# A change to a kernel

A Trainium2 kernel in raw Bass. Each change is traced through the code before it is run; then its result is given, and at the end why.

## The inputs

From the reference program:

~~~python
D_MODEL = 1024
BATCH = 1
SEQ = 512
DEPTH = 2
CHUNK = 64
N_META = 16
N_A_LAYERS = DEPTH // 2
N_B_LAYERS = DEPTH - N_A_LAYERS
S5_GROUP = 16
S5_GROUPS = D_MODEL // S5_GROUP
S5_STATE = 64
S5_MIN_STEP = 1e-3
S5_MAX_STEP = 1e-1
N_HEADS = 16
N_KV_HEADS = 4
HEAD_DIM = 64
GQ = N_HEADS // N_KV_HEADS
WINDOW = 128
WINDOW_CHUNKS = WINDOW // CHUNK
FFN_DIM = 2816
CONV_WIDTH = 3
RMS_EPS = 1e-6
NEG_INF = -1e30
kernel_name = 'yoco_s5_swa_sink_convffn_meta'
_drawn_inputs = setup_inputs
def setup_inputs(seed: int = 0) -> dict:
    key = jax.random.key(seed)
    ks = jax.random.split(key, 24)
    nrm = jax.random.normal
    f32 = jnp.float32
    D, F, G, P, Hc = D_MODEL, FFN_DIM, S5_GROUPS, S5_STATE, S5_GROUP
    qd, kvd = N_HEADS * HEAD_DIM, 2 * N_KV_HEADS * HEAD_DIM
    n_idx = jnp.arange(P, dtype=f32)
    return {
        'x': nrm(ks[0], (BATCH, SEQ, D), f32),
        'meta': nrm(ks[1], (N_META, D), f32),
        's5_norm': 1.0 + 0.02 * nrm(ks[2], (N_A_LAYERS, D), f32),
        's5_lambda_re': -0.5 + 0.01 * nrm(ks[3], (N_A_LAYERS, G, P), f32),
        's5_lambda_im': math.pi * n_idx + 0.01 * nrm(ks[4], (N_A_LAYERS, G, P), f32),
        's5_log_step': jax.random.uniform(ks[5], (N_A_LAYERS, G), f32, math.log(S5_MIN_STEP), math.log(S5_MAX_STEP)),
        's5_b_re': nrm(ks[6], (N_A_LAYERS, G, P, Hc), f32) * (2 * Hc) ** -0.5,
        's5_b_im': nrm(ks[7], (N_A_LAYERS, G, P, Hc), f32) * (2 * Hc) ** -0.5,
        's5_c_re': nrm(ks[8], (N_A_LAYERS, G, Hc, P), f32) * (2 * P) ** -0.5,
        's5_c_im': nrm(ks[9], (N_A_LAYERS, G, Hc, P), f32) * (2 * P) ** -0.5,
        's5_d': nrm(ks[10], (N_A_LAYERS, D), f32),
        's5_w_glu': nrm(ks[11], (N_A_LAYERS, D, 2 * D), f32) * D ** -0.5,
        'kv_norm': 1.0 + 0.02 * nrm(ks[12], (D,), f32),
        'w_kv': nrm(ks[13], (D, kvd), f32) * D ** -0.5,
        'attn_norm': 1.0 + 0.02 * nrm(ks[14], (N_B_LAYERS, D), f32),
        'w_q': nrm(ks[15], (N_B_LAYERS, D, qd), f32) * D ** -0.5,
        'sinks': 0.5 * nrm(ks[16], (N_B_LAYERS, N_HEADS), f32),
        'w_o': nrm(ks[17], (N_B_LAYERS, qd, D), f32) * qd ** -0.5,
        'ffn_norm': 1.0 + 0.02 * nrm(ks[18], (DEPTH, D), f32),
        'ffn_w_up': nrm(ks[19], (DEPTH, D, 2 * F), f32) * D ** -0.5,
        'ffn_conv': nrm(ks[20], (DEPTH, CONV_WIDTH, 2 * F), f32) * CONV_WIDTH ** -0.5,
        'ffn_w_down': nrm(ks[21], (DEPTH, F, D), f32) * F ** -0.5,
        'final_norm': 1.0 + 0.02 * nrm(ks[22], (D,), f32),
    }
def setup_inputs(seed=0):
    import zlib
    import numpy as np
    out = dict(_drawn_inputs(seed))
    spreads = {}
    factors = {'s5_norm': 5.671,
     's5_lambda_re': 8.0,
     's5_b_re': 2.898,
     's5_b_im': 2.92,
     's5_c_re': 2.888,
     's5_c_im': 2.876,
     'kv_norm': 8.0,
     'attn_norm': 8.0,
     'sinks': 4.288,
     'ffn_norm': 2.784,
     'final_norm': 2.825}
    for name, (base, spread) in spreads.items():
        noise = np.random.default_rng([zlib.crc32(name.encode()), seed]).standard_normal(out[name].shape)
        drawn = base * np.exp(spread * noise) if base else spread * noise
        out[name] = __import__('jax').numpy.asarray(drawn.astype(out[name].dtype))
    for name, factor in factors.items():
        out[name] = (out[name] * factor).astype(out[name].dtype)
    return out
~~~

## The kernel

This version passes the check below. Parts that the changes do not touch are left out, as marked.

~~~python
from contextlib import ExitStack
import numpy as np
import concourse.bass as bass
from concourse import mybir
F32 = mybir.dt.float32
F32R = mybir.dt.float32r
I32 = mybir.dt.int32
ACT = mybir.ActivationFunctionType
ALU = mybir.AluOpType
AX = mybir.AxisListType
P = 128
D = 1024
SEQ = 512
META = 16
L = SEQ + META
HALF = L // 2
KD = D // P
# ... lines 18 to 20 left out
G, S, HC = 64, 64, 16
T = 8
NC = L // T
PAIRS = G // 2
# ... lines 25 to 30 left out
CH = 64
NCH = SEQ // CH
NQ = NCH + 1
BAND = 2 * CH
KEYS = BAND + META
HD = 64
HEADS = 16
KVH = 4
HP = HEADS // 2
CONV = 3
LIVE = (META - (CONV - 1)) // 4 * 4
# ... lines 42 to 44 left out
Q_LEAD = META - LIVE
# ... lines 46 to 48 left out
GRP = 3
# ... lines 50 to 53 left out
KC = KD // 2
# ... lines 55 to 67 left out
        self.eng, self.sem, self.base, self.moving, self.k = eng, sem, 0, None, 0
# ... lines 69 to 79 left out
    def link(self, ins):
        self.did(ins)
        self.sync()
# ... lines 83 to 88 left out
def trunk(nc, x, meta, s5_norm, s5_lambda_re, s5_lambda_im, s5_log_step, s5_b_re, s5_b_im, s5_c_re, s5_c_im,
# ... lines 90 to 99 left out
        def put(self, name, cols, dtype=F32):
            assert self.col + cols <= self.end, (name, self.col + cols - self.end)
            t = at(name, self.col, cols, dtype)
            self.col += (cols + 7) // 8 * 8
            return t
    W_RAW, W_SPL = KF * P, 2 * KF * P
# ... lines 106 to 108 left out
    Z_SPL = Z_RAW + W_RAW
    Z_A = Z_SPL + W_SPL
    Z_B = Z_A + 2 * KD * L
    Z_C = Z_B + 2 * KF * L
    C_COLS = last - first - Z_C
    z = Zone(Z_K, Z_H - Z_K)
    ident = z.put("ident", P)
# ... lines 116 to 123 stand in the diff
    G_KV, G_ATT, G_FIN = 1, 2, 4
    cw = conv_w[:].rearrange("p (l t m) -> p l t m", l=2, t=3)
    h = at("h", Z_H, KD * L)[:].rearrange("p (k n) -> p k n", k=KD)
# ... lines 127 to 133 left out
    Z_X = Z_A + 2 * KF * L
    za = Zone(Z_A, 2 * KD * L)
    xg_hi = tiles(za.put("xg_hi", KD * L, F32R), KD)
    xg_lo = tiles(za.put("xg_lo", KD * L, F32R), KD)
    za = Zone(Z_X, 2 * KD * L)
# ... lines 139 to 146 left out
    def column(t, m):
        return t[:, m:m + 1] if isinstance(m, int) else t[:, bass.ds(m, 1)]
    za = Zone(Z_A, 2 * KD * L)
# ... lines 150 to 162 left out
    Z_TOEP = Z_B + G * NC + 2 * PAIRS * (T + 1) * HC
    xn = at("xn", Z_TOEP, G * TH)[:].rearrange("p (g t h) -> p g t h", g=G, t=T)
    xt = at("xt", Z_TOEP, 4 * D)
    xt_meta = at("xt_meta", Z_B + G * NC + PAIRS * (T + 1) * HC, D)
    zc = Zone(Z_C, C_COLS)
    phase = zc.put("phase", PAIRS * 3 * NV)[:].rearrange("p (q r c) -> p q r c", q=PAIRS, r=3)
    after = lambda r: phase[:, :, r, MID_C + 1:NV]
    before = lambda r: phase[:, :, r, 0:MID_C][:, :, ::-1]
# ... lines 171 to 201 left out
    sinkrow = at("sinkrow", Z_SPL + W_RAW + 2048 + 4 * P, HEADS)
# ... lines 203 to 206 left out
    kern_scratch = nc.dram_tensor("kern_scratch", (8, 8, HC, 2 * TH - HC), F32, kind="Internal").ap()
# ... lines 208 to 214 left out
    rinv8 = zc.put("rinv8", L)
# ... lines 216 to 220 left out
    dist = zc.put("dist", NQ * KEYS)[:].rearrange("p (n j) -> p n j", n=NQ)
    vcur = zc.put("vcur", NCH * HD)[:].rearrange("p (n d) -> p n d", n=NCH)
    zc = Zone(Z_C + 3 * L + 2 * L, 2 * L + 2 * L)
    mneg = tiles(zc.put("mneg", 2 * NQ), 2)
    den = tiles(zc.put("den", 2 * NQ), 2)
    esnk = tiles(zc.put("esnk", 2 * NQ), 2)
    rden = tiles(zc.put("rden", 2 * NQ), 2)
    dint = zc.put("dint", KEYS * NQ, I32)
    zb = Zone(Z_A, 2 * KF * L)
    xq_hi = tiles(zb.put("xq_hi", KD * L, F32R), KD)
    xq_lo = tiles(zb.put("xq_lo", KD * L, F32R), KD)
    ao_hi = tiles(zb.put("ao_hi", KD * L, F32R), KD)
    ao_lo = tiles(zb.put("ao_lo", KD * L, F32R), KD)
# ... lines 234 to 240 stand in the diff
    pt = za.put("pt", NQ * P)[:].rearrange("p (n q) -> p n q", n=NQ)
    ptm = za.put("ptm", GRP * P)[:].rearrange("p (t q) -> p t q", t=GRP)
    vmet = za.put("vmet", GRP * HD)[:].rearrange("p (n d) -> p n d", n=GRP)
    za = Zone(Z_X, 2 * KD * L)
    otok = za.put("otok", 4 * D)[:].rearrange("p (n c) -> p n c", n=4)
# ... lines 246 to 252 left out
    with ctx:
        sem = lambda name: ctx.enter_context(nc.semaphore(name))
        slot = [ctx.enter_context(nc.psum_tensor(f"slot{n}", [P, 2, 512], F32)) for n in range(4)]
        acc_of = lambda n: slot[n][:, :, 0:HALF]
        halves = lambda ap: ap.rearrange("p (a n) -> p a n", a=2)
        live_of = lambda n: slot[n][:, :, 0:(L - LIVE) // 2]
        real_of = lambda n: slot[n][:, :, 0:SEQ // 2]
        ubuf_of = lambda q: slot[2 + q][:, :, :].rearrange("p a n -> p (a n)")
# ... lines 261 to 268 stand in the diff
        C_COPIED, ROWS_COPIED, CONV_COPIED, U_COPIED = 2, 3, 4, 5
        angles_ready, sincos_ready, lpow_ready, args_ready, turns_ready, ssq5_ready, rst5_ready, xn_ready = (
            sem(n) for n in ("angles_ready", "sincos_ready", "lpow_ready", "args_ready", "turns_ready", "ssq5_ready",
                             "rst5_ready", "xn_ready"))
        bbar_ready, bpad_zero, bpad_ready, rhot_ready = (
            sem(n) for n in ("bbar_ready", "bpad_zero", "bpad_ready", "rhot_ready"))
        cpow_ready, win_dve, win_pool, skip_ready, kern_ready = (
            sem(n) for n in ("cpow_ready", "win_dve", "win_pool", "skip_ready",
                             "kern_ready"))
        bank_full, v_full, z_ready, gy_ready = (sem(n) for n in ("bank_full", "v_full_s5", "z_ready", "gy_ready"))
        win_copied = sem("win_copied")
        toep_in = [sem(f"toep_in{n}") for n in range(8)]
        kern_out = [sem(f"kern_out{n}") for n in range(2)]
        gy_out = [sem(f"gy_out{n}") for n in range(4)]
        gy_in = [sem(f"gy_in{n}") for n in range(4)]
        h_full, glu_x_hi, glu_x_lo = (sem(n) for n in ("h_full", "glu_x_hi", "glu_x_lo"))
        h_copied = [sem(f"h_copied{n}") for n in range(2)]
        glu_sig, glu_mul = sem("glu_sig"), sem("glu_mul")
        RES = ("glu", "dn0", "o", "dn1")
        h_done, sq_done, acc_zero, acc_done, x_hi_done, x_lo_done = (
            {p: sem(f"{n}_{p}") for p in RES} for n in ("h_done", "sq_done", "acc_zero", "acc_done", "x_hi_done",
                                                        "x_lo_done"))
        stat_full, stat_read, rinv_ready = (
            {p: sem(f"{n}_{p}") for p in ("glu", "dn0", "o")} for n in ("stat_full", "stat_read", "rinv_ready"))
        UPS = ("up0", "up1")
        up_evicted, tap_done, conv_gate, silu_done, act_done, act_hi_done, act_lo_done = (
            {p: sem(f"{n}_{p}") for p in UPS} for n in ("up_evicted", "tap_done", "conv_gate", "silu_done", "act_done",
                                                        "act_hi_done", "act_lo_done"))
        dint_set, dist_abs, dist_set, pads_zero = (sem(n) for n in ("dint_set", "dist_abs", "dist_set", "pads_zero"))
        kv_evicted, vt_full, v_copied, k_written, v_written, k_in, v_in = (
            sem(n) for n in ("kv_evicted", "vt_full", "v_copied", "k_written", "v_written", "k_in", "v_in"))
        xq_hi_done, xq_lo_done, q_evicted, scores_done, m_ready, exp_done, rden_ready, p_ready = (
            sem(n) for n in ("xq_hi_done", "xq_lo_done", "q_evicted", "scores_done", "m_ready", "exp_done",
                             "rden_ready", "p_ready"))
        pt_full, pt_copied, pv_done, ao_hi_done, ao_lo_done = (
            sem(n) for n in ("pt_full", "pt_copied", "pv_done", "ao_hi_done", "ao_lo_done"))
        hg_done, ot_full, ot_copied, fin_full, fin_rms, fin_rinv, scaled_act, scaled_dve, written = (
            sem(n) for n in ("hg_done", "ot_full", "ot_copied", "fin_full", "fin_rms", "fin_rinv", "scaled_act",
                             "scaled_dve", "written"))
        block = ctx.enter_context(nc.Block())
        flat = lambda n: slot[n][:, :, :].rearrange("p a n -> p (a n)")
        PAR = [slot[2][:, 1, n * PAIRS:(n + 1) * PAIRS] for n in range(3)]
# ... lines 311 to 317 stand in the diff
        bank_of, at_bank = {}, 0
        for name in banks:
            if name[0] == "y" and name[-1] == "a" and at_bank % 2:
# ... lines 321 to 339 left out
        def kernel_rows(eng, b):
            for t in range(T):
                src = kern_scratch[b].rearrange("g h c -> h g c")
                eng.dma_start(toep[t * HC:(t + 1) * HC, 8 * b:8 * (b + 1), :],
                              src[:, :, (T - 1 - t) * HC:(2 * T - 1 - t) * HC]).then_inc(toep_in[b], 16)
# ... lines 345 to 349 left out
        def _(sp):
            dma = sp.dma_start
            dma(lrow[0:PAIRS, :], s5_lambda_re[0].rearrange("(q t) s -> q (t s)", t=2)).then_inc(par_in, 16)
            dma(irow[0:PAIRS, :], s5_lambda_im[0].rearrange("(q t) s -> q (t s)", t=2)).then_inc(par_in, 16)
            dma(lst[0:PAIRS, :], s5_log_step[0].rearrange("(q t) -> q t", t=2)).then_inc(par_in, 16)
            for r, c in enumerate((s5_c_re, s5_c_im)):
                dma(craw[r].rearrange("p e s -> p (e s)"),
                    c[0].rearrange("g h s -> (g h) s").rearrange("(p e) s -> p (e s)", e=KD)).then_inc(c_in, 16)
            dma(xc[0:2, :], meta.rearrange("(c t) d -> c (t d)", t=T)).then_inc(x_in[0], 16)
            def input_in(n):
                cols = slice(n * T // 4 * D, (n + 1) * T // 4 * D)
                dma(xc[2:NC, cols], x[0].rearrange("(c t) d -> c (t d)", t=T)[:, cols]).then_inc(x_in[n // 2], 16)
            input_in(0)
            input_in(1)
            for r, b in enumerate((s5_b_re, s5_b_im)):
                dma(brow[r][0:PAIRS].rearrange("p s h -> p (s h)"), b[0].rearrange("(q t) s h -> q (t s h)", t=2)
                    ).then_inc(b_in, 16)
            input_in(2)
            input_in(3)
            sp.wait_ge(x_in[1], 32)
            dma(crow[0:4 * KF, :].rearrange("q (r p) -> q r p", r=3),
                ffn_conv.rearrange("l t (m p) -> (l t m) p", p=P).rearrange("(r q) p -> q r p", r=3)
                ).then_inc(crow_in, 16)
            dma(sinkrow[:, :], sinks[0].partition_broadcast(P)).then_inc(crow_in, 16)
            def load(buf, src, nk, split):
                if split is not None:
                    sp.wait_ge(hi_done, split)
                    sp.wait_ge(lo_done, split)
                dma(buffer_of(raw_all, buf, nk).rearrange("p (k c) -> p k c", k=nk), src).then_inc(raw_landed[buf], 16)
            def half(w, n, col):
                return w[:, n * KC:(n + 1) * KC, bass.ds(col, P)]
            for n in range(4):
                load(n, half(glu_v, n % 2, n // 2 * D), KC, None)
            def kernel_in(b):
                sp.wait_ge(kern_out[b % 2], 16 * (b // 2 + 1))
                kernel_rows(sp, b)
# ... lines 386 to 406 stand in the diff
                    for n in range(4):
                        split = sp.snap(i * 4 + (base + n - 3))
                        load(n, half(w, n % 2, cols[n // 2]), KC, split)
            def down(w, base):
                with sp.Fori(0, KD) as i:
                    col = sp.snap(i * P)
                    for n in range(4):
                        split = sp.snap(i * 4 + (base + n - 3))
# ... lines 415 to 427 left out
            for a in range(2):
                sp.wait_ge(kv_evicted, a + 1)
                dma(k_scratch[2 * a:2 * a + 2].rearrange("t d n -> (t d) n"), kvt[:, a, :]).then_inc(k_written, 16)
            def k_load(j, scored):
                kj = k_scratch[bass.ds(j, 1)].rearrange("a d n -> (a d) n") if not isinstance(j, int) else k_scratch[j]
                if scored is not None:
                    sp.wait_ge(scores_done, scored)
                for half in range(2):
                    rows = slice(half * CH, (half + 1) * CH)
                    dma(kcur[rows, 1:NCH, 0:CH],
                        kj[:, META:L - CH].rearrange("d (n f) -> d n f", f=CH)).then_inc(k_in, 16)
                    dma(kcur[rows, 0:NCH, CH:BAND],
                        kj[:, META:L].rearrange("d (n f) -> d n f", f=CH)).then_inc(k_in, 16)
                    dma(kcur[rows, :, BAND:KEYS],
                        kj[:, None, 0:META].to_broadcast([HD, NQ, META])).then_inc(k_in, 16)
# ... lines 443 to 476 left out
        def _(act):
# ... lines 478 to 493 left out
            def gelu_in(k):
                act.wait_ge(gy_out[k % 4], 16 * (k // 4 + 1))
                gelu_rows(act, k, range(SP_ROWS, 8))
            def kernel_out(b):
                act.wait_ge(kern_ready, b + 1)
                act.dma_start(kern_scratch[b].rearrange("g h c -> (g h) c"), kern[b % 2][:, :]
                              ).then_inc(kern_out[b % 2], 16)
            act.dma_start(g5row[0:2, :].rearrange("p (q h) -> p q h", h=HC),
                          s5_norm[0].rearrange("(q t h) -> t q h", t=2, h=HC)).then_inc(g5_in, 16)
            for n, g in enumerate((ffn_norm[0], kv_norm, attn_norm[0], ffn_norm[1], final_norm, s5_norm[0], s5_d[0])):
                act.dma_start(grow[n * KD:(n + 1) * KD, :], g.rearrange("(k p) -> k p", p=P)).then_inc(rows_in, 16)
# ... lines 505 to 508 left out
            run(pm["c"][:, :], pm["c"][:, :], ACT.Copy, scale=-2.0, bias=1.0).then_inc(sincos_ready, 1)
            def output_factors():
                act.wait_ge(first_full, C_FULL)
                for r in range(2):
                    run(cpow[r][:, :, 0, :], slot[1][:, r, :].rearrange("p (q h) -> p q h", q=PAIRS), ACT.Copy,
                        scale=(1.0, -1.0)[r]).then_inc(first_copied, 1)
                act.wait_ge(first_full, ROWS_FULL)
                run(gains[:, :], ROWS[:, 0:7 * KD], ACT.Copy).then_inc(first_copied, 1)
            def conv_rows():
                act.wait_ge(first_full, CONV_FULL)
                run(conv_w[:, :], ROWS[:, 7 * KD:7 * KD + 12 * KF], ACT.Copy).then_inc(first_copied, 1)
            def sink_rows():
# ... lines 521 to 527 stand in the diff
                if t == T // 2:
                    act.wait_ge(x_in[1], 32)
                if t >= 2:
                    chain.wait(chain.value() - 1)
                chain.did(run(junk[0:NC, (t % 2) * D:(t % 2 + 1) * D], xc[0:NC, t * D:(t + 1) * D], ACT.Square,
                              accum_out=ssq5[0:NC, t:t + 1]))
            def input_copy(b):
                act.wait_ge(first_full, U_FULL + b)
                run(u5[:, 8 * b:8 * (b + 1), :].rearrange("p (a g) c -> p a (g c)", a=2),
                    slot[b % 2][:, :, 0:4 * NC], ACT.Copy).then_inc(first_copied, 1)
            def input_map(b):
                for r in range(2):
                    name = f"w{b}{'ab'[r]}"
                    bank_wait(act, name)
                    run(win[b][:, r].rearrange("p q s -> p (q s)"), in_bank(name), ACT.Copy).then_inc(win_copied, 1)
            def kernels(b):
                if b == 0:
                    act.wait_ge(consts_set, 4)
                if b >= 2:
                    act.wait_ge(kern_out[b % 2], 16 * (b // 2))
                name = f"g{b}"
                bank_wait(act, name)
                run(kern[b % 2][:, TH - HC:], in_bank(name)[:, 0:TH], ACT.Copy).then_inc(kern_ready, 1)
            def padded_b():
                act.wait_ge(bpad_zero, 1)
                act.wait_ge(bbar_ready, 1)
                for g2 in range(2):
                    part = slice(g2 * S, (g2 + 1) * S)
                    ins = run(bpad_all[part, :, :, g2, :], bbar_all[part], ACT.Copy)
                ins.then_inc(bpad_ready, 1)
            def turns(step):
                if step == 0:
                    act.wait_ge(args_ready, 1)
                    run(after(1), after(2), ACT.Sin, scale=-TURN)
                    chain.link(run(after(0), after(2), ACT.Sin, scale=0.5 * TURN))
                elif step == 1:
                    chain.link(run(after(0), after(0), ACT.Square))
                    chain.link(run(after(0), after(0), ACT.Copy, scale=-2.0, bias=1.0))
            def mirror(half):
                q16 = slice(half * PAIRS // 2, (half + 1) * PAIRS // 2)
                run(before(0)[:, q16], after(0)[:, q16], ACT.Copy)
                run(before(1)[:, q16], after(1)[:, q16], ACT.Copy, scale=-1.0)
                run(before(2)[:, q16], after(1)[:, q16], ACT.Copy)
                run(after(2)[:, q16], after(1)[:, q16], ACT.Copy, scale=-1.0).then_inc(turns_ready, 1)
# ... lines 572 to 581 left out
            def glu_operand(k):
                act.wait_ge(gy_in[k % 4], 16 * 8 * (k // 4 + 1))
                act.wait_ge(v_full, 5 + (k * L + L - 1) // (8 * P) if k < 7 else 8)
                run(xg_hi[:, k, :], x_raw[:, k, :], ACT.Copy).then_inc(glu_x_hi, 1)
            def stream(k):
                act.wait_ge(h_full, k + 1)
                run(h[:, k, 0:META + 2 * P], slot[2 + k % 2][:, 0, 0:META + 2 * P], ACT.Copy)
                run(h[:, k, META + 2 * P:L], slot[2 + k % 2][:, 1, 0:2 * P], ACT.Copy).then_inc(h_copied[k % 2], 1)
            act.wait_ge(consts_set, 1)
# ... lines 591 to 596 left out
            run(ssq5[0:NC, :], ssq5[0:NC, :], ACT.Sqrt, scale=1.0 / D, bias=eps[0:NC, :]).then_inc(ssq5_ready, 1)
            conv_rows()
            act.wait_ge(rst5_ready, 1)
            for t in range(T):
                run(xn[0:NC, :, t, :], xc[0:NC, t * D:(t + 1) * D].rearrange("c (g h) -> c g h", g=G), ACT.Copy,
                    scale=rst5[0:NC, t:t + 1]).then_inc(xn_ready, 1)
            act.wait_ge(xn_ready, T)
            input_map(0)
            input_copy(0)
            input_copy(1)
            padded_b()
            kernels(0)
            input_map(1)
# ... lines 610 to 636 stand in the diff
                gelu(b)
# ... lines 638 to 645 stand in the diff
                        if n == 2:
                            act.wait_ge(win_pool, 8 - POOL_MAPS)
                            act.wait_ge(win_dve, POOL_MAPS)
                        run(buffer_of(w_hi_all, n, KC), buffer_of(raw_all, n, KC), ACT.Copy).then_inc(hi_done, 1)
                if b >= 1:
                    gelu_in(b - 1)
                if b >= 3:
                    glu_operand(b - 3)
            gelu_in(7)
# ... lines 655 to 658 left out
            def residual(p, m, par, g):
# ... lines 660 to 662 left out
                run(sq[:, par, :], tile_of(h, m), ACT.Square).then_inc(sq_done[p], 1)
# ... lines 664 to 667 left out
            def rms(p):
                act.wait_ge(stat_full[p], 1)
                run(halves(rinv[:, :]), acc_of(3), ACT.Sqrt, scale=1.0 / D, bias=eps[:, :]).then_inc(stat_read[p], 1)
            def gate(m, par):
# ... lines 672 to 674 left out
                run(halves(sig[:, par, :]), acc_of(2 * par + 1), ACT.Sigmoid).then_inc(glu_sig, 1)
# ... lines 676 to 750 left out
            def out_copy(m, par):
                act.wait_ge(ot_full, m + 1)
                o = otok[:, :, m * P:(m + 1) * P] if isinstance(m, int) else otok[:, :, bass.ds(act.snap(m * P), P)]
                run(o, slot[2 + par][:, 0, :].rearrange("p (n c) -> p n c", n=4), ACT.Copy).then_inc(ot_copied, 1)
            def attention():
                rms("dn0")
                for k in range(KD):
                    if k % 2 == 0:
                        split_at(S_KV, 0, 4 + k // 2, KC)
                    run(xq_hi[:, k, :], h[:, k, :], ACT.Copy, scale=gain(G_ATT)[:, k:k + 1]).then_inc(xq_hi_done, 1)
# ... lines 761 to 763 left out
                run(vtok[:, 0:4, :].rearrange("p n (a c) -> p a n c", a=2),
                    slot[2][:, :, :].rearrange("p a (n c) -> p a n c", n=4), ACT.Copy).then_inc(v_copied, 1)
                run(vtok[0:META, 4, :], slot[3][0:META, 0, 0:2 * P], ACT.Copy).then_inc(v_copied, 1)
                def heads(j, hp, par):
                    for t in range(GRP):
                        three = slice(GRP * t, GRP * (t + 1))
# ... lines 770 to 776 stand in the diff
                    for n in range(2):
                        split_at(S_Q, j, 4 + 2 * par + n, KC)
                    act.wait_ge(pv_done, hp + 1)
                    run(tile_of(ao_hi, hp, META, L), slot[2][:, 1, :], ACT.Copy)
                    run(tile_of(ao_hi, hp, 0, META), slot[3][:, 0, 0:META], ACT.Copy).then_inc(ao_hi_done, 1)
# ... lines 782 to 805 left out
            run(rinv[:, 0:4], slot[3][:, 1, 0:4], ACT.Sqrt, scale=1.0 / D, bias=eps[:, :]).then_inc(fin_rms, 1)
            act.wait_ge(fin_rinv, 1)
            for n in (0, 2):
                run(otok[:, n, :], otok[:, n, :], ACT.Copy, scale=rinv[:, n:n + 1]).then_inc(scaled_act, 1)
        @block.tensor
        def _(pe):
            mm, tr = nc.tensor.matmul, nc.tensor.transpose
# ... lines 813 to 858 left out
            def input_map(b):
                pe.wait_ge(*((win_dve, b + 1) if b < POOL_MAPS else (win_pool, b + 1 - POOL_MAPS)))
                if b == 0:
                    pe.wait_ge(first_copied, CONV_COPIED)
                for r in range(2):
                    ps = begin_bank(f"w{b}{'ab'[r]}")
                    for q in range(4):
                        ins = tr(ps[:, q * P:(q + 1) * P], win_t[:, b % 2, r, q].rearrange("p t h -> p (t h)"),
                                 ident[:, :])
                    ins.then_inc(bank_full, 1)
# ... lines 869 to 883 left out
            def kernels(b):
                pe.wait_ge(skip_ready, 1)
                pe.wait_ge(bpad_ready, 1)
                pe.wait_ge(cpow_ready, b + 1)
                ps = begin_bank(f"g{b}")
                rows = lambda n: slice(n * 2 * HC, (n + 1) * 2 * HC)
                for r in range(2):
                    for n in range(4):
                        mm(ps[rows(n), 0:TH], bpad[r][:, 4 * b + n].rearrange("p g h -> p (g h)"),
                           cpow[r][:, 4 * b + n, 0:T, :].rearrange("p k h -> p (k h)"), start=r == 0, stop=False)
                for n in range(4):
                    ins = mm(ps[rows(n), 0:HC], ident[:, rows(n)], skip[:, b, :], start=False, stop=True)
                ins.then_inc(bank_full, 1)
            def outputs(k):
# ... lines 898 to 900 left out
                for n in range(4):
# ... lines 902 to 906 left out
                    for r in range(2):
                        for x in range(2):
                            part = slice(x * S, (x + 1) * S)
# ... lines 910 to 914 left out
            def stream(k):
# ... lines 916 to 923 left out
                tr(ps[:, 0, 0:META], xt_meta[0:META, k * P:(k + 1) * P], ident[0:META, 0:META])
                for n in range(4):
                    col = (META, META + P, 0, P)[n]
                    ins = tr(ps[:, n // 2, col:col + P], xt[:, n * D + k * P:n * D + (k + 1) * P], ident[:, :])
                ins.then_inc(h_full, 1)
            input_map(0)
            inputs(0)
            inputs(1)
            kernels(0)
            input_map(1)
# ... lines 934 to 948 stand in the diff
            additions(2)
            outputs(0)
            kernels(4)
            additions(3)
            outputs(1)
            kernels(5)
# ... lines 955 to 967 stand in the diff
            outputs(7)
            def slab(s, chunks, buf, dst, x_hi, x_lo, ready=None, part=None, tokens=ALL_TOKENS, used=(1,) * 4):
                nk = sum(chunks)
                start, stop = part or (0, nk)
# ... lines 972 to 993 left out
            def statistics(p):
                pe.wait_ge(acc_done[p], KD)
                for half in range(2):
                    ins = mm(slot[3][:, half, 0:HALF], ones[:, :], acc[:, half * HALF:(half + 1) * HALF],
# ... lines 998 to 1002 left out
            def glu_pair(m, e):
                def column(q, part=None, used=(1, 1)):
                    slab(m * 4 + (S_GLU + 2 * q), (KC, KC), 2 * q, 2 * e + q, xg_hi, xg_lo,
                         ready=glu_ready if isinstance(m, int) and m == 0 and q == 0 else None, part=part, used=used)
# ... lines 1007 to 1015 stand in the diff
                        pe.wait_ge(h_copied[q], KD // 2)
                    elif q == 0:
# ... lines 1018 to 1025 stand in the diff
                for e in range(2):
                    glu_pair(pe.snap(i * 2 + e), e)
            def up(p, base, before, slot_free, tokens):
                def tile(m):
# ... lines 1030 to 1063 left out
            def attention():
# ... lines 1065 to 1073 left out
                def q_slab(hp, e, first=False, part=None):
# ... lines 1075 to 1079 left out
                    elif part is None or part[0] == 0:
                        pe.wait_ge(q_evicted, hp)
# ... lines 1082 to 1089 left out
                    ins = tr(slot[3][0:META, 0, a * P:(a + 1) * P], kvt[:, 2 + a, 0:META], ident[:, :])
                ins.then_inc(vt_full, 1)
                pe.wait_ge(v_copied, 2)
                bank = [slot[1][:, 0, :], slot[1][:, 1, :], slot[2][:, 0, :]]
# ... lines 1094 to 1105 stand in the diff
                        pe.wait_ge(q_evicted, HP)
                        pe.wait_ge(ao_hi_done, HP - 1)
                        pe.wait_ge(ao_lo_done, HP - 1)
                        slab(S_O, (KC, KC), 0, 0, ao_hi, ao_lo, tokens=LIVE_TOKENS, part=(0, HP - 1))
                    def transposes(t):
                        pe.wait_ge(p_ready, hp * GRP + (t + 1))
                        for n in range(GRP):
                            tr(bank[t][:, n * P:(n + 1) * P], prob[:, e, GRP * t + n, 0:BAND], ident[:, :])
                        tr(bank[t][0:GRP * META, GRP * P:(GRP + 1) * P], probm[:, e, GRP * t:GRP * (t + 1), :].rearrange("p n j -> p (n j)"),
                           ident[:, :]).then_inc(pt_full, 1)
                    def product(t):
                        pe.wait_ge(pt_copied, hp * GRP + (t + 1))
                        for n in range(GRP):
# ... lines 1119 to 1128 stand in the diff
                    transposes(1)
                    if ahead:
                        q_slab(hp + 1, 1 - e, part=(Q_PART, KD))
                    transposes(2)
                    if not peeled or hp >= 1:
                        pe.wait_ge(ao_lo_done, hp)
# ... lines 1135 to 1137 left out
                    if ahead:
                        pe.wait_ge(q_evicted, hp + 2)
# ... lines 1140 to 1151 left out
                def o_tile(m, e):
                    if isinstance(m, int) and m == 0:
                        pe.wait_ge(ao_hi_done, HP)
                        pe.wait_ge(ao_lo_done, HP)
                    elif isinstance(m, int) and m == 1:
                        pe.wait_ge(pt_copied, GRP * HP)
                    else:
                        pe.wait_ge(h_done["o"], m - 1)
                    slab(m * 2 + S_O, (KC, KC), 2 * e, e, ao_hi, ao_lo, tokens=LIVE_TOKENS,
                         part=(HP - 1, HP) if isinstance(m, int) and m == 0 else None)
# ... lines 1162 to 1194 left out
        def _(dve):
            chain = Chain(dve, dve_chain)
            tt, ts, stt = nc.vector.tensor_tensor, nc.vector.tensor_scalar, nc.vector.scalar_tensor_tensor
# ... lines 1198 to 1203 left out
            def exp_small(o, src, v, n, f, q, whole):
# ... lines 1205 to 1215 left out
                link(stt(o, q, 1.0, whole.bitcast(F32), ALU.add, ALU.mult))
            def cmul(o, a, b, tmp):
# ... lines 1218 to 1221 left out
                chain.sync()
                tt(o[0], o[0], tmp[0], ALU.subtract)
                chain.did(tt(o[1], o[1], tmp[1], ALU.add))
# ... lines 1225 to 1232 stand in the diff
            dve.wait_ge(first_full, PAR_FULL)
            copy(a["li"], PAR[1])
            ts(a["lr"], PAR[0], -1e-4, None, ALU.min)
# ... lines 1236 to 1238 left out
            ts(a["n"], a["th"], float(1 / (2 * np.pi)), MAGIC, ALU.mult, ALU.add)
            link(ts(a["m"], a["th"], float(8 / (2 * np.pi)), MAGIC, ALU.mult, ALU.add))
            ts(a["n"], a["n"], MAGIC, None, ALU.subtract)
# ... lines 1242 to 1247 left out
            ts(a["a"], a["a"], -PI_IN, PI_IN, ALU.max, ALU.min).then_inc(angles_ready, 1)
# ... lines 1249 to 1432 left out
            def attention():
                inverse_rms("dn0", scaled=True)
                dve.wait_ge(rinv_ready["dn0"], 2)
                for q in range(4):
                    dve.wait_ge(slab_used, S_KV + 2 * q + 2)
                    tt(halves(kvt[:, q, :]), acc_of(q), halves(rinv[:, :]), ALU.mult).then_inc(kv_evicted, 1)
                    for k in range(2 * q, 2 * q + 2):
                        dve.wait_ge(xq_hi_done, k + 1)
                        stt(xq_lo[:, k, :], h[:, k, :], gain(G_ATT)[:, k:k + 1], f32(xq_hi[:, k, :]),
                            ALU.mult, ALU.subtract).then_inc(xq_lo_done, 1)
                dve.wait_ge(dist_set, 1)
                bank = [slot[1][:, 0, :], slot[1][:, 1, :], slot[2][:, 0, :]]
                def q_out(hp, e):
# ... lines 1446 to 1467 stand in the diff
                        dve.wait_ge(exp_done, hp * GRP + (t + 1))
                        link(tt(rden[:, e, three], den[:, e, three], esnk[:, e, three], ALU.add))
                        nc.vector.reciprocal(rden[:, e, three], rden[:, e, three]).then_inc(rden_ready, 1)
# ... lines 1471 to 1476 left out
                    for t in range(GRP):
                        if ahead and t == GRP - 1:
                            q_out(hp + 1 if isinstance(hp, int) else dve.snap(hp + 1), 1 - e)
                        three = slice(GRP * t, GRP * (t + 1))
                        dve.wait_ge(pt_full, hp * GRP + (t + 1))
                        if t == 0 and (not isinstance(hp, int) or hp >= 1):
                            dve.wait_ge(pv_done, hp)
# ... lines 1484 to 1486 left out
                    dve.wait_ge(ao_hi_done, hp + 1)
# ... lines 1488 to 1522 left out
        def _(pool):
            chain = Chain(pool, pool_chain)
            link = chain.link
            tt, ts, memset = nc.gpsimd.tensor_tensor, nc.gpsimd.tensor_scalar, nc.gpsimd.memset
# ... lines 1527 to 1545 left out
            tt(same[:, :], same[:, :], blocks[:, 7], ALU.add).then_inc(consts_set, 1)
# ... lines 1547 to 1552 left out
            def output_maps(b):
                q4 = slice(4 * b, 4 * b + 4)
                c0 = [cpow[r][:, q4, 0, None, :].to_broadcast([P, 4, T, HC]) for r in range(2)]
                lp = [lpow[r][:, 1:T + 1, q4].rearrange("p k q -> p q k")[:, :, :, None].to_broadcast([P, 4, T, HC])
                      for r in range(2)]
                o = [cpow[r][:, q4, 1:T + 1, :] for r in range(2)]
                tmp = ptmp[:, :].rearrange("p (q k h) -> p q k h", q=4, k=T)
                tt(o[0], c0[0], lp[0], ALU.mult)
                link(tt(tmp, c0[1], lp[1], ALU.mult))
                tt(o[1], c0[1], lp[0], ALU.mult)
                link(tt(o[0], o[0], tmp, ALU.add))
                link(tt(tmp, c0[0], lp[1], ALU.mult))
                tt(o[1], o[1], tmp, ALU.subtract).then_inc(cpow_ready, 1)
                pool.wait_ge(cpow_ready, b + 1)
            def input_maps(b):
                bank_wait(pool, f"w{b - 2}b")
                lp = [lpow[r][:, T - 1::-1, 4 * b:4 * b + 4].rearrange("p t q -> p q t")[:, :, :, None]
                      .to_broadcast([P, 4, T, HC]) for r in range(2)]
                bb = [bbar[r][:, 4 * b:4 * b + 4, None, :].to_broadcast([P, 4, T, HC]) for r in range(2)]
                o = [win_t[:, b % 2, r] for r in range(2)]
                tmp = ptmp[:, :].rearrange("p (q t h) -> p q t h", q=4, t=T)
                tt(o[0], lp[0], bb[0], ALU.mult)
                link(tt(tmp, lp[1], bb[1], ALU.mult))
                tt(o[1], lp[0], bb[1], ALU.mult)
                link(tt(o[0], o[0], tmp, ALU.subtract))
                link(tt(tmp, lp[1], bb[0], ALU.mult))
                tt(o[1], o[1], tmp, ALU.add).then_inc(win_pool, 1)
# ... lines 1580 to 1589 stand in the diff
                pool.wait_ge(hi_done, s + 1)
                tt(buffer_of(w_lo_all, buf, nk), buffer_of(raw_all, buf, nk), f32(buffer_of(w_hi_all, buf, nk)),
                   ALU.subtract).then_inc(lo_done, 1)
            def add_square(p, m, par):
# ... lines 1594 to 1598 left out
                tt(acc[:, :], acc[:, :], sq[:, par, :], ALU.add).then_inc(acc_done[p], 1)
# ... lines 1600 to 1637 left out
            def distances(half):
# ... lines 1639 to 1642 left out
                part, io = slice(half * CH, (half + 1) * CH), nc.gpsimd.iota
# ... lines 1644 to 1663 left out
            def attention():
# ... lines 1665 to 1680 left out
                def heads(hp, e):
                    for t in range(GRP):
                        three = slice(GRP * t, GRP * (t + 1))
# ... lines 1684 to 1730 left out
~~~

## The check

Each version is built for the chip and then run in the instruction-level simulator with its race detector on. The run must end, and the outputs must be finite and agree with the reference within bounds. A version can fail by a data race, a semaphore race, a deadlock, NaN or inf, wrong values, a read of memory that it has not written, or a refusal by the build. The simulator fills memory that was never written with NaN and refuses most reads of bytes that still belong to an earlier tile.

## Change 1, to the kernel above

~~~diff
--- before.py
+++ after.py
@@ -116,8 +116,8 @@
     ones = z.put("ones", P)
     gains = z.put("gains", 7 * KD)
     conv_w = z.put("conv_w", 2 * 3 * 2 * KF)
-    negslope = z.put("negslope", HP)
-    sink = z.put("sink", HP)
+    negslope = z.put("negslope", 2 * HP)
+    sink = z.put("sink", 2 * HP)
     eps = z.put("eps", 1)
     gain = lambda g: gains[:, g * KD:(g + 1) * KD]
     G_FFN = [0, 3]
@@ -234,7 +234,9 @@
     kvt = tiles(zb.put("kvt", 4 * L), 4)
     vtok = zb.put("vtok", 5 * 2 * P)[:].rearrange("p (n c) -> p n c", n=5)
     za = Zone(Z_X, 2 * KD * L)
-    qt = za.put("qt", 2 * NQ * P)[:].rearrange("p (e n x f) -> p e n x f", e=2, n=NQ, x=2)
+    SWAP = (0, 1, 0)
+    of_group = lambda t, g: t[:, SWAP[g] * HP:(SWAP[g] + 1) * HP]
+    qt = za.put("qt", 2 * NQ * CH)[:].rearrange("p (e n f) -> p e n f", e=2, n=NQ)
     kcur = za.put("kcur", NQ * KEYS)[:].rearrange("p (n j) -> p n j", n=NQ)
     prob = za.put("prob", 2 * NQ * KEYS)[:].rearrange("p (b n j) -> p b n j", b=2, n=NQ)
     probm = za.put("probm", 2 * NQ * META)[:].rearrange("p (b n j) -> p b n j", b=2, n=NQ)
@@ -261,8 +263,8 @@
         raw_landed = [sem(f"raw_landed{b}") for b in range(NB)]
         hi_done, lo_done, slab_used = sem("hi_done"), sem("lo_done"), sem("slab_used")
         act_chain, dve_chain, pool_chain = sem("act_chain"), sem("dve_chain"), sem("pool_chain")
-        consts_set, par_in, rows_in, crow_in, b_in, c_in, g5_in, xt_in = (
-            sem(n) for n in ("consts_set", "par_in", "rows_in", "crow_in", "b_in", "c_in", "g5_in", "xt_in"))
+        consts_set, par_in, rows_in, crow_in, b_in, c_in, g5_in = (
+            sem(n) for n in ("consts_set", "par_in", "rows_in", "crow_in", "b_in", "c_in", "g5_in"))
         x_in = [sem(f"x_in{n}") for n in range(2)]
         first_full, first_copied = sem("first_full"), sem("first_copied")
         PAR_FULL, GAIN_FULL, C_FULL, ROWS_FULL, B_FULL, CONV_FULL, U_FULL = range(1, 8)
@@ -311,7 +313,7 @@
         ROWS = slot[2][:, 1, P:512]
         GAIN = slot[2][:, 0, :].rearrange("p (q h) -> p q h", q=PAIRS)
         B_RAW = [slot[3][:, r, :].rearrange("p (h q) -> p q h", q=PAIRS) for r in range(2)]
-        ORDER = "w0 g0 w1 w2 w3 g1 w4 g2 w5 g3 y0 g4 y1 g5 y2 g6 y3 g7 w6 y4 w7 y5 y6 y7"
+        ORDER = "w0 g0 w1 w2 w3 g1 w4 g2 w5 g3 y0 g4 y1 g5 y2 g6 w6 y3 g7 w7 y4 y5 y6 y7"
         banks = []
         for step in ORDER.split():
             banks += [step] if step[0] == "g" else [step + "a", step + "b"]
@@ -386,21 +388,28 @@
             def gelu_in(k):
                 sp.wait_ge(gy_out[k % 4], 16 * (k // 4 + 1))
                 gelu_rows(sp, k, range(SP_ROWS))
-            def stream_in(n):
-                dma(xt[:, n * D:(n + 1) * D], x[0, n * P:(n + 1) * P, :]).then_inc(xt_in, 16)
+            def stream_in(k):
+                dma(xt[:, :].rearrange("p (n d) -> p n d", n=4)[:, :, k * P:(k + 1) * P],
+                    x[0].rearrange("(n p) d -> p n d", p=P)[:, :, k * P:(k + 1) * P]).then_inc(x_in[k // 4], 16)
+            for b in range(4):
+                sp.wait_ge(first_full, U_FULL + b)
+                kernel_in(b)
             sp.wait_ge(first_full, U_FULL + 7)
-            for b in range(4):
-                kernel_in(b)
             for b in range(4, 8):
                 gelu_in(b - 4)
                 kernel_in(b)
-            for k in range(4, 7):
+            for k in range(4, 6):
                 gelu_in(k)
             bank_wait(sp, "y3b")
-            dma(xt_meta[0:META, :], meta).then_inc(xt_in, 16)
-            for n in range(4):
-                stream_in(n)
+            dma(xt_meta[0:META, :], meta).then_inc(x_in[0], 16)
+            stream_in(0)
+            stream_in(1)
+            gelu_in(6)
+            stream_in(2)
+            stream_in(3)
             gelu_in(7)
+            for k in range(4, KD):
+                stream_in(k)
             def two_streams(w, start, turns, other, base):
                 with sp.Fori(start, turns) as i:
                     cols = [sp.snap(i * P + c) for c in (0, other)]
@@ -521,7 +530,9 @@
                 act.wait_ge(crow_in, 32)
                 for half in range(2):
                     part = slice(half * CH, (half + 1) * CH)
-                    run(sink[part, :], sinkrow[part, :].rearrange("p (a b) -> p a b", b=2)[:, :, half], ACT.Copy)
+                    for other in range(2):
+                        run(sink[part, other * HP:(other + 1) * HP],
+                            sinkrow[part, :].rearrange("p (a b) -> p a b", b=2)[:, :, half ^ other], ACT.Copy)
             def squares(t):
                 if t == 0:
                     act.wait_ge(x_in[0], 48)
@@ -610,27 +621,27 @@
             kernel_out(0)
             input_copy(2)
             input_copy(3)
+            turns(0)
             input_map(2)
-            turns(0)
-            input_map(3)
-            kernels(1)
             input_copy(4)
-            kernel_out(1)
             input_copy(5)
             turns(1)
+            input_map(3)
             input_copy(6)
             input_copy(7)
             mirror(0)
-            input_map(4)
             act.wait_ge(first_full, B_FULL)
             decay(0, 8)
+            kernels(1)
+            kernel_out(1)
+            input_map(4)
             kernels(2)
+            kernel_out(2)
             input_map(5)
-            kernel_out(2)
             kernels(3)
-            mirror(1)
             kernel_out(3)
             decay(8, PAIRS)
+            mirror(1)
             sink_rows()
             run(ssq5[:, 0:1], eps[:, :], ACT.Gelu_apprx_tanh)
             for b in range(8):
@@ -638,8 +649,8 @@
                 if b < 4:
                     kernels(b + 4)
                     kernel_out(b + 4)
-                if b in (3, 4):
-                    input_map(b + 3)
+                if b in (2, 3):
+                    input_map(b + 4)
                 if b == 4:
                     for n in range(NB):
                         act.wait_ge(raw_landed[n], 16)
@@ -770,7 +781,7 @@
                         act.wait_ge(m_ready, hp * GRP + (t + 1))
                         for n in range(GRP * t, GRP * (t + 1)):
                             if n == GRP * t + 1:
-                                run(esnk[:, par, three], mneg[:, par, three], ACT.Exp, bias=column(sink, hp))
+                                run(esnk[:, par, three], mneg[:, par, three], ACT.Exp, bias=column(of_group(sink, t), hp))
                             ins = run(prob[:, par, n, :], prob[:, par, n, :], ACT.Exp, bias=mneg[:, par, n:n + 1],
                                       accum_out=den[:, par, n:n + 1])
                         ins.then_inc(exp_done, 1)
@@ -934,15 +945,15 @@
             inputs(2)
             inputs(3)
             input_map(2)
-            input_map(3)
             inputs(4)
             inputs(5)
-            kernels(1)
+            input_map(3)
             inputs(6)
             inputs(7)
-            input_map(4)
             additions(0)
             additions(1)
+            kernels(1)
+            input_map(4)
             kernels(2)
             input_map(5)
             kernels(3)
@@ -955,13 +966,13 @@
             additions(4)
             outputs(2)
             kernels(6)
+            input_map(6)
             additions(5)
             outputs(3)
             kernels(7)
-            input_map(6)
+            input_map(7)
             additions(6)
             outputs(4)
-            input_map(7)
             additions(7)
             outputs(5)
             outputs(6)
@@ -1007,9 +1018,10 @@
                 if isinstance(m, int) and m == 0:
                     for q in range(2):
                         pe.wait_ge(z_ready, 7 + q)
-                        column(q, (0, KD - 1), ((1, 0), (0, 0))[q])
-                    column(0, (KD - 1, KD), (0, 2))
-                    column(1, (KD - 1, KD), (0, 1))
+                        column(q, (0, KC), ((1, 0), (0, 0))[q])
+                    for k in range(KC, KD):
+                        for q in range(2):
+                            column(q, (k, k + 1), ((0, 2), (0, 1))[q])
                     return
                 for q in range(2):
                     if isinstance(m, int) and m == 1:
@@ -1018,8 +1030,9 @@
                         pe.wait_ge(glu_mul, m - 1)
                     column(q)
             glu_pair(0, 0)
-            pe.wait_ge(xt_in, 16 * 5)
             for k in range(KD):
+                if k % 4 == 0:
+                    pe.wait_ge(*((x_in[0], 48 + 16 * 5), (x_in[1], 32 + 16 * 4))[k // 4])
                 stream(k)
             glu_pair(1, 1)
             with pe.Fori(1, KD // 2) as i:
@@ -1094,12 +1107,18 @@
                 o_real, o_meta = slot[2][:, 1, :], slot[3][:, 0, :]
                 def heads(j, hp, e, ahead):
                     peeled = isinstance(hp, int)
-                    for t in range(GRP):
-                        for n in range(GRP):
-                            ins = mm(bank[t][:, n * KEYS:(n + 1) * KEYS],
-                                     qt[:, e, GRP * t + n].rearrange("p x f -> p (x f)"), kcur[:, GRP * t + n, :],
-                                     start=True, stop=True)
-                        ins.then_inc(scores_done, 1)
+                    def score(t, n):
+                        for x in range(2):
+                            part, rows = (slice(h * CH, (h + 1) * CH) for h in (x, x ^ SWAP[t]))
+                            ins = mm(bank[t][rows, n * KEYS:(n + 1) * KEYS], qt[part, e, GRP * t + n, :],
+                                     kcur[part, GRP * t + n, :], start=True, stop=True)
+                        if n == GRP - 1:
+                            ins.then_inc(scores_done, 1)
+                    for n in range(GRP):
+                        score(0, n)
+                        score(1, n)
+                    for n in range(GRP):
+                        score(2, n)
                     if ahead:
                         q_slab(hp + 1, 1 - e, part=(0, Q_PART))
                     else:
@@ -1119,10 +1138,11 @@
                             blk = GRP * t + n
                             for half in range(2):
                                 part = slice(half * HD, (half + 1) * HD)
+                                src = slice((half ^ SWAP[t]) * HD, ((half ^ SWAP[t]) + 1) * HD)
                                 o = o_real[part, blk * CH:(blk + 1) * CH] if blk < NCH else o_meta[part, 0:CH]
                                 if blk < NCH:
-                                    mm(o, vcur[:, blk, :], pt[:, blk, part], start=True, stop=False)
-                                ins = mm(o, vmet[:, n, :], ptm[:, t, part],
+                                    mm(o, vcur[:, blk, :], pt[:, blk, src], start=True, stop=False)
+                                ins = mm(o, vmet[:, n, :], ptm[:, t, src],
                                          start=blk == NCH, stop=True)
                         return ins
                     transposes(0)
@@ -1225,8 +1245,9 @@
                 chain.sync()
             for hp in range(HP):
                 for half in range(2):
-                    nc.vector.memset(negslope[half * CH:(half + 1) * CH, hp:hp + 1],
-                                     -float(2.0 ** (-8.0 * (2 * hp + half + 1) / HEADS)))
+                    for other in range(2):
+                        nc.vector.memset(negslope[half * CH:(half + 1) * CH, other * HP + hp:other * HP + hp + 1],
+                                         -float(2.0 ** (-8.0 * (2 * hp + (half ^ other) + 1) / HEADS)))
             a = {n: t[:, :] for n, t in pm.items()}
             for r in range(2):
                 nc.vector.memset(lpow[r][:, 0, :], 1.0 - r)
@@ -1446,22 +1467,20 @@
                     dve.wait_ge(slab_used, hp * 2 + (S_Q + 2))
                     if not isinstance(hp, int) or hp >= 2:
                         dve.wait_ge(scores_done, (hp - 1) * GRP)
-                    for x in range(2):
-                        part = slice(x * HD, (x + 1) * HD)
-                        tt(qt[part, e, 0:NCH, x, :].rearrange("p (a n) f -> p a n f", a=2),
-                           slot[0][part, :, Q_LEAD:Q_LEAD + SEQ // 2].rearrange("p a (n f) -> p a n f", f=CH),
-                           rinv8[part, META:L].rearrange("p (a n f) -> p a n f", a=2, f=CH), ALU.mult)
-                        ins = tt(qt[part, e, NCH, x, LIVE:META], slot[0][part, 0, 0:Q_LEAD], rinv8[part, LIVE:META], ALU.mult)
+                    tt(qt[:, e, 0:NCH, :].rearrange("p (a n) f -> p a n f", a=2),
+                       slot[0][:, :, Q_LEAD:Q_LEAD + SEQ // 2].rearrange("p a (n f) -> p a n f", f=CH),
+                       rinv8[:, META:L].rearrange("p (a n f) -> p a n f", a=2, f=CH), ALU.mult)
+                    ins = tt(qt[:, e, NCH, LIVE:META], slot[0][:, 0, 0:Q_LEAD], rinv8[:, LIVE:META], ALU.mult)
                     ins.then_inc(q_evicted, 1)
                 def heads(hp, e, ahead):
                     def scores(t):
                         three = slice(GRP * t, GRP * (t + 1))
                         dve.wait_ge(scores_done, hp * GRP + (t + 1))
                         s = prob[:, e, three, :]
-                        link(stt(s, dist[:, three, :], column(negslope, hp),
+                        link(stt(s, dist[:, three, :], column(of_group(negslope, t), hp),
                                  bank[t][:, 0:GRP * KEYS].rearrange("p (n j) -> p n j", n=GRP), ALU.mult, ALU.add))
                         link(nc.vector.reduce_max(mneg[:, e, three], s, AX.X))
-                        ts(mneg[:, e, three], mneg[:, e, three], column(sink, hp), -1.0, ALU.max, ALU.mult
+                        ts(mneg[:, e, three], mneg[:, e, three], column(of_group(sink, t), hp), -1.0, ALU.max, ALU.mult
                            ).then_inc(m_ready, 1)
                     def denominators(t):
                         three = slice(GRP * t, GRP * (t + 1))
@@ -1580,10 +1599,10 @@
                 pool.wait_ge(win_pool, b + 1 - POOL_MAPS)
             for b in range(6):
                 output_maps(b)
+            output_maps(6)
             pool.wait_ge(bbar_ready, 1)
-            output_maps(6)
+            input_maps(6)
             output_maps(7)
-            input_maps(6)
             input_maps(7)
             bank_wait(pool, "g7")
             def low(s, buf, nk):
~~~

### Trace

1. Hunks in order.
- negslope and sink grow from HP=8 to 16 columns each.
- SWAP=(0,1,0) and `of_group` are added; qt loses its x dimension and halves.
- xt_in is removed; ORDER's tail now places w6 before y3 and w7 before y4.
- SP: kernel_in(0..3) are gated per block; xt is loaded by column block onto x_in[k//4]; gelu_in(6) moves.
- ACT: sink is filled twice; turns, maps, kernels and mirror are reordered; maps 6 and 7 run at b=2,3; esnk uses the group's sink.
- PE: issue order changes, glu_pair(0) is split by k, stream waits change, scores become two 64-row matmuls, product takes swapped halves.
- DVE: negslope values, single-piece q_out, group columns.
- Pool: input_maps(6) goes before output_maps(7).

2. Constants zone. HP=8 and `put` rounds to 8, so the growth is 16 columns, 64 bytes per partition. The limit is `Zone(Z_K, Z_H - Z_K)`; Z_K and Z_H are in left-out lines, so the total cannot be formed. The qt zone shrinks by 2*9*64=1152 columns.

3. Head mapping. Does group 1 carry the right slopes? For t=1, x=0: part 0:64 is read and rows 64:128 of bank[1] are written, so score half 1 holds head 2hp. The memset with other=1, half=1 gives `2*hp + (half ^ other) + 1` = 2hp+1, the slope argument of head 2hp. Sink uses `half ^ other`, the same. For t=0 and 2, SWAP is 0 and column hp holds the original value. Both DVE uses (negslope, sink) and ACT's esnk use `of_group(...,t)`. Agreed.

4. Back through product. prob's rows become pt's columns, so for t=1 head 0 lies in columns 64:128; `src` for half=0 is (0^1)*64=64:128, written to o rows 0:64. ptm is sliced the same way. Block 8 (meta) is in t=2, unswapped. Consistent.

5. Are the score operands legal? lhsT is qt[part,e,n,:], [64,64]; rhs is kcur[part,n,:], [64,144]; both start at 0 or 64. Output is 64 partitions at 0 or 64, columns up to 432, inside one bank. Every q column previously contracted over 128 rows with one head's half zero; now 64 rows give the same sum.

6. Can row tiles collide? bank[0] rows 0:64 always come from row tile 0, and rows 64:128 from row tile 64; bank[1] is the opposite. The Trainium skill's PSUM page measures the error for different row tiles in one bank × quadrant; here each bank × quadrant has only one row tile in this phase. That page also quotes the vendor's wider wording, by bank, but equally says column tiles may share a bank on disjoint partitions. Each matmul has start and stop, with no accumulation left open for a neighbour's clear to damage.

7. scores_done. Increments sit on (t, n=2, x=1): order is t=0, t=1, t=2, three per hp as before. The TensorE page says matmuls complete in program order, so the last one's increment covers the earlier ones. DVE reads bank[0] while PE may still fill bank[1]: different banks. The removed loop had no waits inside, so interleaving t=0 and t=1 loses none. q_out's `scores_done (hp-1)*GRP` still covers both halves of qt[e].

8. q_out shapes. qt[:,e,0:8,:] is [128,2,4,64]; slot[0] columns 4:260 per half are 2*256; rinv8 16:528 is 512. Block 8 gets columns 12:16. Columns 0:12 of block 8 need the zero fill; the memset of qt (pads_zero) is left out, and its indexing of the lost x dimension cannot be seen.

9. x_in counts. x_in[0]: meta 16 plus inputs 32 = 48, then xt_meta and k=0..3 add 80, total 128, waited as 48+80. x_in[1]: 32 plus k=4..7, 64, total 96, waited as 32+64. ACT's waits for 48 and 32 pass before xn, which precedes U_FULL and hence the new DMAs, so the new DMAs cannot meet them. stream(k) reads only block k of each D, which stream_in(k) wrote, plus xt_meta.

10. xt against toep. xt covers 4096 columns, toep groups 0..31, read by y0..y3. `bank_wait(sp, "y3b")` still precedes every stream_in, and its position follows ORDER.

11. Early kernel_in. toep groups 8b..8b+7 sit over xn groups 8b..8b+7 if toep lies at Z_TOEP (its definition is left out). input_copy(b) fills u5 groups 8b..8b+7 at first_full U_FULL+b, so those xn columns have been transposed when the wait passes. For b=0..3 this frees exactly the written span. kern_out waits are unchanged.

12. Bank order. PE: w0 g0 w1 w2 w3 g1 w4 g2 w5 g3 y0 g4 y1 g5 y2 g6 w6 y3 g7 w7 y4 y5 y6 y7. That is the new ORDER. ACT drains w2, w3, g1, w4, g2, w5, g3, then at b=2 g6 and w6, at b=3 g7 and w7. Equal order, so no crossing there. additions(0),(1) now precede g1; they use slots 0 and 1. Whether g1's bank lies there depends on left-out lines, as do begin_bank's and inputs' waits.

13. Pool. kernels(6) needs cpow_ready 7: output_maps(0..6) precede. input_maps(6) waits w4b, which needs none of w6 or cpow 8. output_maps(7) then feeds g7; input_maps(7) waits w5b. ptmp is protected by the closing waits on cpow_ready and win_pool. bbar_ready is waited before input_maps(6).

14. ACT loop for a cycle: gelu(2) needs y2, g6 and w6 follow, then gelu(3) needs y3, and glu_operand(0) needs v_full 5. At b=4, glu_operand(1) needs 6, from additions(5) before y3. At b=6, k=3 needs 7; additions(6) precedes y4. No cycle among printed lines. turns(0) before input_map(2) depends on when DVE raises args_ready, left out.

15. glu_pair(0). Does `used=(0,2)` fire four times? S_O's part=(0,7) with default ones, followed by (7,8), must total two, so an increment belongs to completing a chunk; only k=7 does so. The sum stays 1+2+1=4. glu_ready goes with q=0 at each k, before q=1's same k. Accumulation stays in separate slots 0 and 1.

16. SP tail. gelu_in(6) after two streams, gelu_in(7) after four: streams need only y3b, so glu_operand(6) and (7) are delayed but not blocked. PE waits for xt after glu_pair(0), and SP's last loads need only gelu_in(7).

17. Weighing. No printed line yields a fault. The riskiest new accesses are the swapped score tiles, closed by `x ^ SWAP[t]` agreeing with `src` and `half ^ other`, and the early toep writes, closed by `sp.wait_ge(first_full, U_FULL + b)`. What remains is bank placement against the earlier additions and the zone total, both in left-out lines. The forecast is a pass, with a race over PSUM slots the next likeliest.

Verdict before the run: it passes the check (chance of passing: 69 in 100).

### Result

The version passed the check. It also gave the right result on a Trainium2 chip.

## Why change 1 passed

A near version failed with a semaphore race:

~~~text
SemaphoreRace: PE (I-3432) waits for semaphore $117 xt_in >= 96, which can be met by SP (I-315) (incremented it to 96) and also by SP (I-318) (incremented it to 144): on hardware the wait may pass after either.
~~~

From that version to this one:

~~~diff
--- before.py
+++ after.py
@@ -264,6 +264,6 @@
         hi_done, lo_done, slab_used = sem("hi_done"), sem("lo_done"), sem("slab_used")
         act_chain, dve_chain, pool_chain = sem("act_chain"), sem("dve_chain"), sem("pool_chain")
-        consts_set, par_in, rows_in, crow_in, b_in, c_in, g5_in, xt_in = (
-            sem(n) for n in ("consts_set", "par_in", "rows_in", "crow_in", "b_in", "c_in", "g5_in", "xt_in"))
+        consts_set, par_in, rows_in, crow_in, b_in, c_in, g5_in = (
+            sem(n) for n in ("consts_set", "par_in", "rows_in", "crow_in", "b_in", "c_in", "g5_in"))
         x_in = [sem(f"x_in{n}") for n in range(2)]
         first_full, first_copied = sem("first_full"), sem("first_copied")
@@ -391,5 +391,5 @@
             def stream_in(k):
                 dma(xt[:, :].rearrange("p (n d) -> p n d", n=4)[:, :, k * P:(k + 1) * P],
-                    x[0].rearrange("(n p) d -> p n d", p=P)[:, :, k * P:(k + 1) * P]).then_inc(xt_in, 16)
+                    x[0].rearrange("(n p) d -> p n d", p=P)[:, :, k * P:(k + 1) * P]).then_inc(x_in[k // 4], 16)
             for b in range(4):
                 sp.wait_ge(first_full, U_FULL + b)
@@ -402,5 +402,5 @@
                 gelu_in(k)
             bank_wait(sp, "y3b")
-            dma(xt_meta[0:META, :], meta).then_inc(xt_in, 16)
+            dma(xt_meta[0:META, :], meta).then_inc(x_in[0], 16)
             stream_in(0)
             stream_in(1)
@@ -1032,5 +1032,6 @@
             glu_pair(0, 0)
             for k in range(KD):
-                pe.wait_ge(xt_in, 16 * (k + 2))
+                if k % 4 == 0:
+                    pe.wait_ge(*((x_in[0], 48 + 16 * 5), (x_in[1], 32 + 16 * 4))[k // 4])
                 stream(k)
             glu_pair(1, 1)
~~~

The exposed spot is the reload of `xt`. Its DMAs are in flight together, and PE may read a column block only once that block has landed.

The near version counted all nine DMAs (`xt_meta` and eight `stream_in`) on `xt_in`, final value 144, and waited at `16 * (k + 2)`. The reported 96 is the wait at k=4. SP I-315 raised the count to 96, but I-318, which raised it to 144, can also meet the wait. These are likely `stream_in(4)` and `stream_in(7)`; the message gives only ids and values.

The rule comes from the message and the DMA skill page: DMAs in flight together can complete out of order, so an intermediate count on a semaphore that they share does not say which bytes landed.

This version waits only for final counts. `x_in[0]` gets 48 from the inputs and 5 x 16 = 80 more, and PE waits for 128. `x_in[1]` gets 32 and 4 x 16 = 64, and PE waits for 96. Every increment is needed, so none can stand in for another.

Reusing `x_in` is safe for the older waits for 48 and 32. SP issues the reloads after `sp.wait_ge(first_full, U_FULL + 7)` and `bank_wait(sp, "y3b")`, past the work that those waits gate. The chip run was also right.

The trace in hindsight. Step 9 decided it: 48 + 80 = 128 and 32 + 64 = 96 are the full counts, and the reloads cannot meet the older waits. It did not say that a partial count would race, and step 17 named score tiles and `toep` as the riskiest accesses instead. Step 8 is incomplete: `q_out` writes only columns 12:16 of block 8 and `score` reads all 64, so columns 16:64 need the earlier fill as well as 0:12.

Steps 2, 8, 10, 11, 12, 14 and 15 leaned on left-out lines: the zone total, the zero fill of `qt`, where `toep` lies, bank placement, `args_ready`, and how `slab` counts `used`. The passing run settles for the simulator that none of these breaks the check.

To carry over. When a load is split into several DMAs that share a semaphore, check that every increment that a wait does not count is ordered after that wait, or after the increments that it counts. If the semaphore is reused, check the same for its earlier waits and the new DMAs.
